# A change to a kernel

A Trainium2 kernel in raw Bass. Each change is traced through the code before it is run; then its result is given, and at the end why.

## The inputs

From the reference program:

~~~python
D_MODEL = 1024
BATCH = 1
SEQ = 1024
DEPTH = 1
DEC_BATCH = 1
DEC_SEQ = 32
PAST_LEN = 128
CHUNK = 64
PLE_DIM = 256
MIX_WIDTH = D_MODEL
CONV_CH = MIX_WIDTH // 2
POOL_CH = MIX_WIDTH - CONV_CH
CONV_K = 31
POOL_WINDOWS = (2, 4, 8, 16)
N_POOL_GROUPS = len(POOL_WINDOWS)
POOL_GROUP = POOL_CH // N_POOL_GROUPS
POOL_HIST = max(POOL_WINDOWS) - 1
IN_COLS = 2 * CONV_CH + POOL_CH
N_EXPERT_GROUPS = 4
EXPERTS_PER_GROUP = 8
N_EXPERTS = N_EXPERT_GROUPS * EXPERTS_PER_GROUP
TOP_K = 2
D_EXPERT = D_MODEL // 2
DISPATCH_BLOCK = 128
EPS = 1e-6
kernel_name = "hybrid_conv_pool_hmoe_stream_step"
~~~

The reference program's inputs, by name, type and shape:

~~~text
x_prompt: float32 [1, 1024, 1024]
x_sample: float32 [1, 32, 1024]
state_conv: float32 [1, 1, 30, 512]
state_pool: float32 [1, 1, 15, 512]
p_prompt: float32 [1, 1, 1024, 256]
p_sample: float32 [1, 1, 32, 256]
g_mix: float32 [1, 1024]
w_in: float32 [1, 1024, 1536]
w_dw: float32 [1, 31, 512]
b_dw: float32 [1, 512]
g_conv_ln: float32 [1, 512]
b_conv_ln: float32 [1, 512]
w_pw: float32 [1, 512, 512]
b_pw: float32 [1, 512]
w_pool: float32 [1, 4, 128, 128]
pool_scale: float32 [1, 512]
w_out: float32 [1, 1024, 1024]
g_ffn: float32 [1, 1024]
w_route_group: float32 [1, 1024, 4]
b_route_group: float32 [1, 4]
w_route_expert: float32 [1, 1024, 32]
b_route_expert: float32 [1, 32]
w_exp_gate: float32 [1, 32, 1024, 512]
w_exp_up: float32 [1, 32, 1024, 512]
w_exp_down: float32 [1, 32, 512, 1024]
g_ple: float32 [1, 1024]
w_ple_gate: float32 [1, 1024, 1024]
b_ple_gate: float32 [1, 1024]
w_ple_proj: float32 [1, 256, 1024]
g_final: float32 [1024]
~~~

## The kernel

This version passes the check below. Parts that the changes do not touch are left out, as marked.

~~~python
from contextlib import ExitStack
import concourse.bass as bass
from concourse import mybir
F32, F32R = mybir.dt.float32, mybir.dt.float32r
BF16, I32 = mybir.dt.bfloat16, mybir.dt.int32
ACT, ALU, AX = mybir.ActivationFunctionType, mybir.AluOpType, mybir.AxisListType
P = 128
D, SEQ, DEC, CH = 1024, 1024, 32, 512
PLE, TAPS, POOL_HIST, POOL_GROUPS = 256, 31, 15, 4
CONV_HIST = TAPS - 1
GROUPS, PER_GROUP, D_EXP = 4, 8, 512
EXPERTS = GROUPS * PER_GROUP
EPS = 1e-6
KD = D // P
KE = D_EXP // P
KC = CH // P
GAP = 32
SAMPLE = SEQ + GAP
TILES = (SAMPLE + DEC + P - 1) // P
ROWS = TILES * P
# ... lines 21 to 23 left out
assert GAP >= CONV_HIST
P_BDW, P_GLN, P_BLN, P_BPW, P_SCALE = TAPS, TAPS + 1, TAPS + 2, TAPS + 3, TAPS + 4
P_CHIST = TAPS + 5
# ... lines 27 to 38 stand in the diff
NEAREST = 1.5 * BLOCK * 2 ** 23
LATE = 4
def matmul3(pe, out, x_hi, x_lo, w_hi, w_lo, start, stop):
    pe.matmul(out, x_hi, w_hi, start=start, stop=False)
    pe.matmul(out, x_hi, w_lo, start=False, stop=False)
# ... lines 44 to 61 stand in the diff
    if type(n) is not int:
        eng.sem_inc(S.waits_met, 1)
    if type(n) is not int or n >= 3:
        eng.wait_ge(S.w_ready[s], n - 1)
    if type(n) is not int:
        eng.sem_inc(S.waits_met, 1)
# ... lines 68 to 88 stand in the diff
    for k, (dst, got) in enumerate(((S.room[0:2], S.y1_in), (S.room[2:4], S.y2_in))):
        pool.indirect_dma_start(out=dst[t % 2], out_offset=None, in_=S.y_rows[:, :],
                                in_offset=bass.IndirectOffsetOnAxis(ap=S.out_row[:, k, t:t + 1], axis=0)).then_inc(got[t % 2], 16)
def late_project(pe, S, t, ps, halves=(0, 1)):
    pe.wait_ge(S.proj_w_loaded, 32)
    for h in halves:
        for k in range(PLE // P):
            half = slice(h * 512, (h + 1) * 512)
# ... lines 97 to 99 left out
def late_leave(act, S, t, ps):
    act.wait_ge(S.late_projected, t - LATE + 1)
    act.activation(S.late_rows[t - LATE], ps, ACT.Copy).then_inc(S.late_left, 1)
# ... lines 103 to 120 left out
STEPS_BEFORE = tuple(sum(VEC_TAPS[:v]) - v for v in range(2 * KC))
# ... lines 122 to 127 left out
def front(nc, S, i):
# ... lines 129 to 136 left out
    with ExitStack() as ctx:
        sb = lambda n, s, d=F32, at=ctx: at.enter_context(nc.sbuf_tensor(n, s, d))
        sem = lambda n: S.stack.enter_context(nc.semaphore(n))
# ... lines 140 to 143 left out
        S.rstd_ffn = rstd2
# ... lines 145 to 151 left out
        with ExitStack() as first:
# ... lines 153 to 162 left out
            rows = sb("param_rows", [P_ALL, CH], F32, first)
# ... lines 164 to 193 left out
        x_loaded = [sem(f"x_loaded{j}") for j in range(3)]
        gain_loaded, par_loaded, const_set = sem("gain_loaded"), sem("par_loaded"), sem("const_set")
        squared, mean_ready, rstd_ready = S.squared[0], S.mean_ready[0], S.rstd_ready[0]
        norm_ready, turned, hi_ready, lo_ready = sem("norm_ready"), S.turned, S.hi_ready, S.lo_ready
        side_turned, side_left = sem("side_turned"), sem("side_left")
        w_loaded, w_hi_ready, w_split, z_ready = (
            {s: sem(f"{n}_{s}") for s in PARTS} for n in ("w_in_loaded", "w_in_hi_ready", "w_in_split", "z_ready"))
        inv_step = sem("inv_step")
        sig_ready, a_ready, a_whole, tail_read = S.sig_ready, sem("a_ready"), sem("a_whole"), sem("tail_read")
        conv_step, conv_done = sem("conv_step"), sem("conv_done")
        product_ready, product_added, taps_left = sem("product_ready"), sem("product_added"), sem("taps_left")
        u_left, u_whole, window_step, pool_done = sem("u_left"), sem("u_whole"), sem("window_step"), sem("pool_done")
        wo_loaded, wo_hi_ready, wo_split = [sem(f"w_out_loaded{h}") for h in range(2)], sem("w_out_hi_ready"), sem("w_out_split")
# ... lines 207 to 215 left out
        S.x2_stored, S.h2_stored = x2_stored, h2_stored
        last_ready, last_turned, last_left = sem("last_rows_ready"), sem("last_rows_turned"), sem("last_rows_left")
        taps_of = [(c, slice(0, SPLIT)) for c in range(KC)] + [(c, slice(SPLIT, COLS)) for c in range(KC)]
        with nc.Block(no_gpsimd_drain=True) as block:
# ... lines 220 to 327 left out
            def _(pool):
                pool.memset(S.ident[:, :], 0.0).then_inc(const_set, 1)
                pool.wait_ge(const_set, 1)
                pool.affine_select(out=S.ident[:, :], in_=S.ident[:, :], compare_op=ALU.not_equal, fill=1.0,
                                   base=0, pattern=[[-1, P]], channel_multiplier=1).then_inc(const_set, 1)
# ... lines 333 to 355 left out
                def add_taps(count):
                    for _ in range(count):
# ... lines 358 to 360 left out
                        of = lambda q: product[q % 2][:, 0:cols.stop - cols.start]
# ... lines 362 to 412 left out
            def _(act):
# ... lines 414 to 494 left out
                def o_to_hi(m, first, last):
# ... lines 496 to 499 left out
                    for n in range(first, last):
                        b, q = BLOCK_ORDER[n], m * BLOCKS + n
                        act.wait_ge(o_ready, q + 1)
                        of = o_hi[m % 2][:, (b + KC) % KD, 0:part_width[m]]
# ... lines 504 to 743 left out
            def _(dve):
# ... lines 745 to 773 left out
                def taps(count):
                    for _ in range(count):
# ... lines 776 to 780 left out
                        base = STEPS_BEFORE[v]
# ... lines 782 to 796 left out
                def window(c, e):
# ... lines 798 to 801 left out
                    src = u_ext if e == 0 else sums[(e - 1) % 2]
                    if e <= c:
                        d = 1 << e
                        first = 2 * d - 1
# ... lines 806 to 1109 left out
            def _(pe):
                def turn(t):
# ... lines 1112 to 1234 left out
                def out_products(t, h, ks=range(KD)):
# ... lines 1236 to 1242 left out
                    for k in ks:
                        of = slice(j * P, j * P + n)
# ... lines 1245 to 1362 left out
def tables(sb):
    T, E = TILES, EXPERTS
# ... lines 1365 to 1375 stand in the diff
    return t
def routing_tables(pool, S):
    T, E, t, made = TILES, EXPERTS, S.tables, S.tables_made
    iota = lambda out, pattern, base, step: pool.iota(out, pattern=pattern, base=base, channel_multiplier=step,
                                                      allow_small_or_imprecise_dtypes=True)
    iota(t.idx_off[:, :], [[1, E]], -E, 0)
# ... lines 1382 to 1397 stand in the diff
    pool.memset(t.tri[:, :], 1.0)
    pool.memset(t.ones[:, :], 1.0).then_inc(made, 1)
# ... lines 1400 to 1410 stand in the diff
        pool.affine_select(out=rows[:, :, T - 1], in_=rows[:, :, T - 1], compare_op=ALU.is_ge, fill=0.0,
                           base=-GAP, pattern=[[0, 2]], channel_multiplier=1).then_inc(made, 1)
    pool.wait_ge(made, 3 + FIXED)
    for rows in (t.valid, t.valid_by_block):
        pool.affine_select(out=rows[:, :, T - 1], in_=rows[:, :, T - 1], compare_op=ALU.is_ge, fill=0.0,
                           base=GAP + DEC - 1, pattern=[[0, 2]], channel_multiplier=-1)
    by_line = lambda lines, step: [[LINE * step, lines], [0, 2 * T], [step, LINE]]
    iota(t.experts[:, :, :, :], by_line(E // LINE, 1), 1, 0)
    iota(t.lanes[:, :, :, :], by_line(BLOCK // LINE, -1), 0, 0)
    iota(t.numbers[:, :, :, :], by_line(LINES, BLOCK), BLOCK, 0)
def routing(nc, S):
    T, E, G, C8 = TILES, EXPERTS, GROUPS, PER_GROUP
    with ExitStack() as ctx:
        sb = lambda n, s, d=F32: ctx.enter_context(nc.sbuf_tensor(n, s, d))
        sem = lambda n: S.stack.enter_context(nc.semaphore(n))
        bias, tab = S.route_bias, S.tables
# ... lines 1427 to 1430 left out
        row_parts = [sb(f"row_token_part{j}", [P, 2 * T, BLOCK], BF16) for j in range(2)]
        at_item = sb("at_item", [P, LINES, 2 * T, LINE], BF16)
# ... lines 1433 to 1436 left out
        eid, number = sb("eid", [P, 2, T]), sb("expert_number", [P, 2 * T, LINE], BF16)
        oh = sb("onehot", [P, E // LINE, 2 * T, LINE], BF16)
        ohs = sb("onehot_sum", [P, T, E], BF16)
        lines_of = lambda ap: ap.rearrange("p a (b j) -> p b a j", j=LINE)
        t32 = sb("t32", [P, E // LINE, 2 * T, LINE])
        count_col, key_col, key_row, place = sb("count_col", [P, 1]), sb("key_col", [P, 1]), sb("key_row", [P, E]), sb("place", [P, 1])
        above, spread_at, order = sb("above", [P, E]), sb("spread_at", [P, E]), sb("order", [P, 1])
        order_diag, at_order = sb("order_diag", [P, E]), sb("at_order", [P, E], BF16)
# ... lines 1445 to 1451 stand in the diff
        ps_tot = ctx.enter_context(nc.psum_tensor("ps_tot", [P, T, E], F32))
        ps_items = ctx.enter_context(nc.psum_tensor("ps_items", [P, LINES * LINE], F32))
        flat_tot = ps_tot[:, :, :].rearrange("p t n -> p (t n)")
# ... lines 1455 to 1460 stand in the diff
        ps_proj = ctx.enter_context(nc.psum_tensor("ps_proj", [P, D], F32))
        p_loaded, sample_loaded, proj_w_loaded = S.p_loaded, S.sample_loaded, S.proj_w_loaded
        p_turned, p_left, projected, proj_left = sem("p_turned"), sem("p_left"), sem("projected"), sem("proj_left")
# ... lines 1464 to 1470 stand in the diff
            def _(sp):
                def store(t):
                    sp.wait_ge(proj_left, 2 * t + 2)
                    sp.dma_start(S.proj_rows[t * P:(t + 1) * P, :], proj_out[t % SLOTS][:, :]).then_inc(proj_stored[t % SLOTS], 16)
                for s in PIECES:
                    piece_from(sp, S, s, S.work[s], slice(0, 1), S.first_loaded[s // DOWN[0]])
                sp.wait_ge(S.x2_stored[2], 16 * (T // 3))
                for t in range(LATE):
                    store(t)
# ... lines 1480 to 1485 stand in the diff
            @block.scalar
            def _(act):
                def leave_p(t):
# ... lines 1489 to 1492 left out
                    act.activation(out, ps_pt[t % 2][:, :, :], ACT.Copy).then_inc(p_left, 1)
                def leave_proj(t, halves=(0, 1)):
                    if t >= SLOTS:
                        act.wait_ge(proj_stored[t % SLOTS], t // SLOTS * 16)
                    for h in halves:
                        half = slice(h * 512, (h + 1) * 512)
                        act.wait_ge(projected, 2 * t + h + 1)
                        act.activation(proj_out[t % SLOTS][:, half], ps_proj[:, half], ACT.Copy).then_inc(proj_left, 1)
# ... lines 1501 to 1517 left out
            def _(pe):
# ... lines 1519 to 1539 left out
                def count_tokens():
                    for t in range(T):
                        pe.matmul(ps_count_col, ohs[:, t, :], tab.ones[:, 0:1], start=(t == 0), stop=(t == T - 1))
                    for t in range(T):
                        last = pe.matmul(ps_count_row, tab.ones[:, 0:E], ohs[:, t, :], start=(t == 0), stop=(t == T - 1))
                    last.then_inc(ranked, 1)
                def rank_tokens():
                    pe.matmul(ps_rank[:, :, :, :], tab.tri[:, :], lines_of(ohs[:, :, :]), start=True, stop=False)
                    for t in range(T - 1):
                        later = T - 1 - t
                        pe.matmul(ps_rank[:, :, t + 1:, :], tab.ones[:, :],
# ... lines 1551 to 1559 stand in the diff
                pe.wait_ge(proj_w_loaded, 16)
                project(0, 0)
# ... lines 1562 to 1576 left out
                pe.matmul(ps_ends, block_rows[0:E, :], tab.sums[0:E, E:], start=True, stop=True).then_inc(ranked, 1)
                pe.matmul(ps_expert, tab.expert_row[0:E, :], at_order[0:E, :], start=True, stop=True).then_inc(ranked, 1)
# ... lines 1579 to 1581 left out
                project(3, 0, (0,))
                pe.wait_ge(to_place, 1)
# ... lines 1584 to 1593 stand in the diff
            @block.vector
            def _(dve):
                links = [0]
                def step(ins):
                    links[0] += 1
                    ins.then_inc(chain, 1)
                    dve.wait_ge(chain, links[0])
                tt = lambda o, a, b, op: step(dve.tensor_tensor(o, a, b, op))
                ts = lambda o, a, s1, s2, o1, o2=None: step(
# ... lines 1603 to 1631 left out
                dve.sem_inc(to_rank, 1)
                tt(g4[:, :, :], lg[:, :, 0:G], bc(best[:, :].unsqueeze(2), [P, T, G]), ALU.subtract)
                tt(m2[:, :], m2[:, :], m1[:, :], ALU.subtract)
                dve.sem_inc(to_exp, 1)
# ... lines 1636 to 1646 left out
                dve.sem_inc(to_rank, 1)
# ... lines 1648 to 1652 left out
                dve.sem_inc(to_rank, 1)
                ts(tab.sums[0:E, E:2 * E], ps_order, order[0:E, :], float(BLOCK), ALU.is_ge, ALU.mult)
                ts(at_order[0:E, :], tab.idx[0:E, :], order[0:E, :], None, ALU.is_equal)
                dve.sem_inc(to_rank, 1)
# ... lines 1657 to 1669 left out
                dve.sem_inc(to_place, 1)
                tt(lines_of(row_parts[1][:, :, :]), at_row[:, :, :, :], of_lines(tab.tile_ids[:, :, :], BLOCK // LINE), ALU.mult)
                dve.sem_inc(to_place, 1)
                dve.wait_ge(ranked, 4)
                ends, total = ps_ends[:, 0:E], ps_ends[:, E:E + 1]
                ts(ended[:, :], ends, tab.own_lane[:, :], None, ALU.is_le)
                ts(n1[:, :], total, 1.0 / BLOCK, -1.0, ALU.mult, ALU.add)
                red(owner[:, :], ended[:, :], ALU.add)
# ... lines 1678 to 1692 stand in the diff
                step(dve.reciprocal(gw[:, :], gw[:, :]))
                ts(best[:, :], m2[:, :], 1.0, None, ALU.add)
                step(dve.reciprocal(best[:, :], best[:, :]))
                tt(S.gate[:, 0, :], best[:, :], gw[:, :], ALU.mult)
                tt(S.gate[:, 1, :], S.gate[:, 0, :], m2[:, :], ALU.mult)
def experts(nc, S, ple_gate, ple_proj, gains):
    with ExitStack() as ctx:
        sb = lambda n, s, d=F32: ctx.enter_context(nc.sbuf_tensor(n, s, d))
# ... lines 1701 to 1717 stand in the diff
        expert_of = lambda eng, i: eng.value_load(S.item_expert[0:1, bass.ds(i, 1)], min_val=0, max_val=EXPERTS - 1)
        side = [slice(j * BLOCK, (j + 1) * BLOCK) for j in range(SIDES)]
        share = lambda width, j: slice(j * width // SIDES, (j + 1) * width // SIDES)
        with nc.Block(no_gpsimd_drain=True) as block:
            @block.sync
            def _(sp):
                for s in PIECES:
                    load_piece(sp, S, s, 2, 1, slice(2, 3))
# ... lines 1726 to 1735 left out
                for rows, src, loaded in zip((S.g_ple_rows, S.b_ple_rows, S.g_final_rows), gains,
                                             (S.g_ple_loaded, S.ple_rows_loaded, S.ple_rows_loaded)):
                    sp.dma_start(rows[:, :], src.partition_broadcast(P)).then_inc(loaded, 16)
# ... lines 1739 to 1742 left out
                for s in range(4):
                    sp.wait_ge(w_ready[s], EXPERTS - 1)
                    sp.wait_ge(S.raw_loaded[s], LANDED[s] * (EXPERTS - 1))
                    sp.dma_start(S.raw[:, 1, s, :].rearrange("p (k n) -> p k n", n=D), ple_gate[:, 2 * s:2 * s + 2, :])\
                      .then_inc(S.raw_loaded[s], 16)
                for s in DOWN:
                    sp.wait_ge(w_ready[s], EXPERTS - 1)
# ... lines 1750 to 1752 left out
                sp.dma_start(S.x2_in[0], S.x2_rows[0:P, :]).then_inc(S.x2_loaded[0], 16)
            @block.gpsimd
# ... lines 1755 to 1761 stand in the diff
                gather(1)
                with pool.Fori(1, n_last) as i:
                    gather(i + 1)
                pool.wait_ge(S.ple_split, 4)
                pool.wait_ge(y_stored, n_last * 16 * SIDES + 32 * SIDES)
                pool.sem_inc(S.waits_met, 1)
                gather_y(pool, S, 0)
            @block.scalar
            def _(act):
                end = final_of(act)
                def take(now, before, slots, items):
# ... lines 1773 to 1783 stand in the diff
                def store_y(i, of=y):
                    act.wait_ge(y_left, i + 2)
                    for j in range(SIDES):
                        act.dma_start(S.y_rows[bass.ds(i * BLOCK, BLOCK), share(D, j)], of[side[j], :])\
                           .then_inc(y_stored, 16)
# ... lines 1789 to 1799 stand in the diff
                        if not final:
                            store_y(i - 1)
                    act.wait_ge(hid_turned, i + 1)
                    act.activation(h_t[:, :, :], ps_h[:, :, :], ACT.Copy).then_inc(ht_ready, 1)
                    if final:
                        store_y(i - 1)
                def gate_hi(s):
                    act.wait_ge(S.raw_loaded[s], LANDED[s] * (EXPERTS - 1) + 16)
                    act.wait_ge(w_ready[s], EXPERTS)
# ... lines 1809 to 1815 stand in the diff
                iteration(end, final=True)
# ... lines 1817 to 1823 left out
            def _(dve):
                end = final_of(dve)
                def take(now, before, slots, items):
# ... lines 1827 to 1843 stand in the diff
                iteration(end, final=True)
                for j in range(SLOTS):
                    dve.wait_ge(S.proj_stored[j], 16 * len(range(j, LATE, SLOTS)))
                for n, s in enumerate((0, 1)):
                    dve.wait_ge(S.raw_loaded[s], LANDED[s] * (EXPERTS - 1) + 16)
                    dve.wait_ge(w_ready[s], EXPERTS)
                    dve.tensor_copy(S.ple_hi[s][:, :], S.raw[:, 1, s, :]).then_inc(S.ple_split, 1)
                    dve.wait_ge(S.ple_split, 2 * n + 1)
                    dve.wait_ge(w_ready[DOWN[s]], EXPERTS)
# ... lines 1853 to 1855 left out
                    gate_lo(dve, S, s)
# ... lines 1857 to 1885 stand in the diff
                    for s in DOWN:
                        pe.wait_ge(w_ready[s], e + 1)
                        for k in range(2 * (s - DOWN[0]), 2 * (s - DOWN[0]) + 2):
                            w = work[s].rearrange("p (k n) -> p k n", k=2)[:, k % 2, :]
                            of, c = divmod(k, KE // SIDES)
# ... lines 1891 to 1912 stand in the diff
                down(end - 1, expert_of(pe, end - 1))
                turn_hid(end)
                down(end, EXPERTS - 1)
# ... lines 1916 to 1919 left out
def embedding_gate(nc, S, y_prompt, y_sample):
    T, LAST = TILES, TILES - 1
    halves = [slice(0, 512), slice(512, D)]
    whole = [slice(0, D)]
# ... lines 1924 to 1929 left out
    with ExitStack() as ctx:
        sb = lambda n, s, d=F32: ctx.enter_context(nc.sbuf_tensor(n, s, d))
        sem = lambda n: S.stack.enter_context(nc.semaphore(n))
# ... lines 1933 to 1940 left out
        psum = lambda n, s: ctx.enter_context(nc.psum_tensor(n, s, F32))
        ps_g, ps_h = [psum(f"ps_gate{j}", [P, D]) for j in range(2)], [psum(f"ps_h3t{j}", [P, KD, P]) for j in range(2)]
        ps_last = ps_h[1][:, :, :].rearrange("p k n -> p (k n)")
        y1_in, y2_in, out_stored = S.y1_in, S.y2_in, [sem(f"out_stored{j}") for j in range(2)]
        proj_loaded = S.proj_loaded
        x3_part, x3_ready, h3_ready, gates = (sem(n) for n in ("x3_part", "x3_ready", "h3_ready", "gates_ready"))
# ... lines 1947 to 1951 left out
        biased, scaled = sem("biased"), sem("scaled6")
        x4_ready, out_ready = sem("x4_ready"), sem("out_ready")
        loads_of = lambda t: t // 2 * 16 + 16
        def weights(part, k, half):
            return part[k // 2][:, (k % 2) * D + half.start:(k % 2) * D + half.stop]
        with nc.Block() as block:
            @block.sync
            def _(sp):
# ... lines 1960 to 1967 left out
                def store(t):
                    for j, cols in enumerate(cols_out(t)):
                        sp.wait_ge(out_ready, n_out(t, j))
                        dst = y_prompt[0, t * P:(t + 1) * P, cols] if t < LAST else y_sample[0, :, cols]
                        rows = slice(0, P) if t < LAST else slice(GAP, GAP + DEC)
                        sp.dma_start(dst, out[t % 2][rows, cols]).then_inc(out_stored[t % 2], 16)
# ... lines 1974 to 1987 left out
            def _(pool):
                def fetch(t):
# ... lines 1990 to 1993 left out
                    pool.sem_inc(S.waits_met, 1)
# ... lines 1995 to 2192 left out
def build(nc, i, o):
    S = Shared()
    S.x2_rows = nc.dram_tensor("x2_rows", [ROWS, D], F32).ap()
    S.h2_rows = nc.dram_tensor("h2_rows", [ROWS, D], F32).ap()
    S.proj_rows = nc.dram_tensor("proj_rows", [ROWS, D], F32).ap()
    S.y_rows = nc.dram_tensor("y_rows", [ITEMS * BLOCK, D], F32).ap()
    S.conv_p, S.pool_p, S.conv_s, S.pool_s = o["conv_p"], o["pool_p"], o["conv_s"], o["pool_s"]
    with ExitStack() as whole:
        S.stack = whole
        sb = lambda n, s, d=F32, at=whole: at.enter_context(nc.sbuf_tensor(n, s, d))
        S.ident, S.ones, S.minus_half = sb("ident", [P, P]), sb("ones", [P, P]), sb("minus_half", [P, 4])
        S.zero = sb("zero_rows", [P, P])
        S.route_bias = sb("route_bias", [P, GROUPS + EXPERTS])
        S.mix_w_loaded = whole.enter_context(nc.semaphore("mix_w_loaded"))
        S.p_cleared, S.p_loaded, S.sample_loaded, S.proj_w_loaded = (
            whole.enter_context(nc.semaphore(n)) for n in ("p_cleared", "p_loaded", "p_sample_loaded", "proj_w_loaded"))
        S.waits_met = whole.enter_context(nc.semaphore("waits_met"))
        S.routed = whole.enter_context(nc.semaphore("routed"))
        S.squared, S.mean_ready, S.rstd_ready = (
            [whole.enter_context(nc.semaphore(f"{n}{j}")) for j in range(2)] for n in ("squared", "mean_ready", "rstd_ready"))
        S.turned, S.hi_ready, S.lo_ready, S.sig_ready = (
            whole.enter_context(nc.semaphore(n)) for n in ("turned", "hi_ready", "lo_ready", "sig_ready"))
# ... lines 2215 to 2221 stand in the diff
        with ExitStack() as early:
            S.raw, weights = sb("raw_weights", [P, 2, 6, PIECE], F32, early), sb("weights", [P, 6, PIECE], F32, early)
# ... lines 2224 to 2230 stand in the diff
        region = sb("mixer", [P, 6 * PIECE], F32, mixer)
        at = [0]
        def part(width, *shape):
            flat = region[:, at[0]:at[0] + width * shape[0]]
            at[0] += width * shape[0]
            return flat.rearrange("p (k n) -> p k n", n=width)
        S.conv, S.pooled = part(COLS, KC), part(COLS, KC)
        S.w_pw, S.w_pool = part(CH, KC), part(P, KC)
        S.state_rows = region[0:90, at[0]:at[0] + CH]
        S.diag = [region[:, at[0] + CH + j * P:at[0] + CH + (j + 1) * P] for j in range(2)]
        assert at[0] + CH + 2 * P <= 6 * PIECE
        S.state_stored, S.y_cleared = (whole.enter_context(nc.semaphore(n)) for n in ("state_stored", "y_cleared"))
        S.room = [region[:, j * D:(j + 1) * D] for j in range(12)]
        S.w_in = i["w_in"][0].rearrange("(k p) n -> p k n", p=P)
        with ExitStack() as routed:
            S.route_bank = routed.enter_context(nc.psum_tensor("ps_route", [P, 512], F32))
            S.ps_route = S.route_bank[:, 0:TILES * (GROUPS + EXPERTS)].rearrange("p (t n) -> p t n", n=GROUPS + EXPERTS)
# ... lines 2248 to 2251 left out
            late_room, _ = sb("late_room", [P, 6 * PIECE]), sb("weights_and_tables", [P, 6 * PIECE + 2 * D + 64])
            S.room = [late_room[:, j * D:(j + 1) * D] for j in range(12)]
# ... lines 2254 to 2261 stand in the diff
            S.late_projected, S.late_left = whole.enter_context(nc.semaphore("late_projected")), whole.enter_context(nc.semaphore("late_left"))
            blocks = lambda w: w[0].rearrange("(k p) n -> p k n", p=P)
            S.proj_stored = [whole.enter_context(nc.semaphore(f"proj_stored{j}")) for j in range(SLOTS)]
            routing(nc, S)
        S.ple_lo += [sb(f"ple_lo{s}", [P, PIECE], F32R) for s in range(2, 4)]
        S.late_w, S.g_final_rows = sb("late_ple_proj", [P, PLE // P, D]), sb("g_final_rows", [P, D])
        S.late_rows = [w[:, h * D:(h + 1) * D] for w in S.work[3:6] for h in range(2)][0:TILES - LATE]
        S.ple_rows_loaded, S.g_ple_loaded = (whole.enter_context(nc.semaphore(n)) for n in ("ple_rows_loaded", "g_ple_loaded"))
        S.y1_in, S.y2_in = ([whole.enter_context(nc.semaphore(f"{n}{j}")) for j in range(2)] for n in ("y1_gathered", "y2_gathered"))
# ... lines 2271 to 2276 left out
def kernel(**inputs):
# ... lines 2278 to 2282 left out
    ins = {n: nc.dram_tensor(n, a.shape, mybir.dt.from_np(a.dtype), kind="ExternalInput").ap() for n, a in arrays.items()}
# ... lines 2284 to 2287 left out
~~~

## The check

Each version is built for the chip and then run in the instruction-level simulator with its race detector on. The run must end, and the outputs must be finite and agree with the reference within bounds. A version can fail by a data race, a semaphore race, a deadlock, NaN or inf, wrong values, a read of memory that it has not written, or a refusal by the build. The simulator fills memory that was never written with NaN and refuses most reads of bytes that still belong to an earlier tile. The race detector takes semaphore waits and drains, with what follows from them, as order. Queue order serves between TensorE's matmuls and transposes, except in the row-tile case below; on another engine it does not order a compute instruction's write after an earlier compute instruction's read, whatever the distance. It also counts as data races, when nothing orders them, two engines on one PSUM bank and 32-partition quadrant, reads included; two matmuls from different row tiles of one tiling mode into one bank and quadrant; and two Pool instructions in which different Q7 cores both read or both write the same 16 partitions, the cores being counted from each operand's start partition. A wait on an engine's compute instruction covers its earlier compute instructions. Most reads of SBUF or PSUM bytes last written under another tensor's name are refused, padding included.

## Change 1, to the kernel above

~~~diff
--- before.py
+++ after.py
@@ -27,12 +27,15 @@
 P_PHIST = P_CHIST + CONV_HIST
 P_ALL = P_PHIST + POOL_HIST
 BLOCK, SIDES = 64, P // 64
+QUAD = 32
+QUARTERS, TURNS = P // QUAD, BLOCK // QUAD
 MAX_BLOCKS = (SEQ + DEC + BLOCK - 1) // BLOCK
 MAX_EXTRA = 2 * (SEQ + DEC) // BLOCK
 ITEMS = EXPERTS + MAX_EXTRA
 PIECE = 2048
 SLOTS = 3
 FIXED = 3
+assert FIXED == QUARTERS - 1
 LINE = 8
 LINES = -(-ITEMS // LINE)
 FIRST = 1 << 22
@@ -44,18 +47,16 @@
     return pe.matmul(out, x_lo, w_hi, start=False, stop=stop)
 GU, DOWN = (0, 1, 2, 3), (4, 5)
 PIECES = GU + DOWN
-LANDED = (32, 32, 32, 32, 16, 16)
+LANDED = (16,) * len(PIECES)
+USED_AT = (0, 0, 1, 1, 2, 3)
 def piece_from(eng, S, s, dst, e, loaded):
     if s in GU:
-        rows = slice(2 * P * s, 2 * P * s + 2 * P)
-        for m in range(2):
-            eng.dma_start(dst.rearrange("p (k m n) -> p k m n", k=2, m=2)[:, :, m, :],
-                          S.w_experts[m][0, e, rows, :].rearrange("o (k p) n -> p (o k) n", p=P)).then_inc(loaded, 16)
+        h, m = divmod(s, 2)
+        src = S.w_experts[m][0, e, :, :].rearrange("o (p h c) n -> p (o h) (c n)", p=P, h=2)[:, h, :]
     else:
         first = 2 * P * (s - DOWN[0])
-        eng.dma_start(dst.rearrange("p (k n) -> p k n", k=2),
-                      S.w_experts[2][0, e, first:first + 2 * P, :].rearrange("o (k p) n -> p (o k) n", p=P))\
-           .then_inc(loaded, 16)
+        src = S.w_experts[2][0, e, first:first + 2 * P, :].rearrange("o (p k) n -> p (o k n)", p=P)
+    eng.dma_start(dst, src).then_inc(loaded, 16)
 def load_piece(eng, S, s, n, slot, e):
     if type(n) is not int or n >= 2:
         eng.wait_ge(S.raw_loaded[s], (n - 1) * LANDED[s])
@@ -68,21 +69,22 @@
     piece_from(eng, S, s, S.raw[:, slot, s, :], e, S.raw_loaded[s])
 def copy_piece(eng, S, n, s, items):
     eng.wait_ge(S.raw_loaded[s], n * LANDED[s])
-    eng.wait_ge(S.w_used[s], items)
+    eng.wait_ge(S.w_used[USED_AT[s]], items)
     raw = S.raw[:, bass.ds((n + 1) % 2, 1), s, :]
     copy = eng.copy if s in (0, 2, 4) else eng.tensor_copy
     copy(S.work[s][:, :], raw).then_inc(S.w_ready[s], 1)
 def gather_tokens(pool, S, i):
     if type(i) is int and i == 0:
-        ids = S.item_tokens[:, 0:1]
+        ids = [S.item_tokens[:, g, 0:1] for g in range(TURNS)]
     else:
-        ids = S.ids[:, :]
-        pool.tensor_copy(ids, S.item_tokens[:, bass.ds(i, 1)]).then_inc(S.ids_ready, 1)
+        pool.tensor_copy(S.ids[:, :], S.item_tokens[:, :, bass.ds(i, 1)].rearrange("p g o -> p (g o)")).then_inc(S.ids_ready, 1)
         pool.wait_ge(S.ids_ready, i)
         pool.sem_inc(S.waits_met, 1)
-    pool.indirect_dma_start(out=S.x_tokens[:, :], out_offset=None,
-                            in_=S.h2_rows.rearrange("t (h n) -> (t h) n", h=SIDES),
-                            in_offset=bass.IndirectOffsetOnAxis(ap=ids, axis=0)).then_inc(S.x_gathered, 16)
+        ids = [S.ids[:, g:g + 1] for g in range(TURNS)]
+    for g in range(TURNS):
+        pool.indirect_dma_start(out=S.x_tokens[:, g, :], out_offset=None,
+                                in_=S.h2_rows.rearrange("t (q n) -> (t q) n", q=QUARTERS),
+                                in_offset=bass.IndirectOffsetOnAxis(ap=ids[g], axis=0)).then_inc(S.x_gathered, 16)
 def gate_lo(dve, S, s):
     dve.tensor_tensor(S.ple_lo[s][:, :], S.raw[:, 1, s, :], S.ple_hi[s][:, :].bitcast(F32), ALU.subtract).then_inc(S.ple_split, 1)
 def gather_y(pool, S, t):
@@ -1365,11 +1367,11 @@
     t = Tables()
     t.idx_off, t.idx = sb("iota_less_32", [P, E]), sb("iota_experts", [P, E])
     t.limit, t.own_lane = sb("block_starts", [P, MAX_BLOCKS - 1]), sb("iota_lanes_by_block", [P, 1])
-    t.own_side, t.own_ids = sb("own_side", [P, 1]), sb("own_half_rows", [P, 1])
+    t.own_quarter, t.own_ids = sb("own_quarter", [P, 1]), sb("own_quarter_rows", [P, 1])
     t.spread, t.tie_row, t.tie_col = sb("spread_order", [P, E]), sb("tie_row", [P, E]), sb("tie_col", [P, 1])
     t.valid, t.valid_by_block, t.first_row = sb("valid_rows", [P, 2, T]), sb("valid_by_block", [P, 2, T]), sb("first_rows", [P, 2, T])
     t.sums = sb("sum_masks", [P, 2 * E + 1])
-    t.tile_ids, t.expert_row = sb("tile_half_rows", [P, 2 * T, LINE], BF16), sb("expert_row", [P, P], BF16)
+    t.tile_ids, t.expert_row = sb("tile_quarter_rows", [P, 2 * T, LINE], BF16), sb("expert_row", [P, P], BF16)
     t.tri, t.ones = sb("earlier", [P, P], BF16), sb("ones_b", [P, P], BF16)
     t.experts, t.lanes = (sb(name, [P, n // LINE, 2 * T, LINE], BF16) for name, n in (("experts_by_row", E), ("lanes_by_row", BLOCK)))
     t.numbers = sb("numbers_by_row", [P, LINES, 2 * T, LINE], BF16)
@@ -1382,16 +1384,16 @@
     iota(t.idx[:, :], [[1, E]], 0, 0)
     iota(t.limit[:, :], [[BLOCK, MAX_BLOCKS - 1]], BLOCK, 0)
     iota(t.own_lane[:, :], [[0, 1]], 0, BLOCK)
-    iota(t.own_ids[:, :], [[0, 1]], 0, SIDES)
+    iota(t.own_ids[:, :], [[0, 1]], 0, QUARTERS)
     iota(t.spread[:, 0:2], [[1, 2]], 0, 0)
     iota(t.spread[:, 2:].rearrange("p (a b) -> p a b", b=6), [[1, 5], [5, 6]], 2, 0)
     iota(t.tie_row[:, :], [[-1, E]], 0, 0)
     iota(t.tie_col[:, :], [[0, 1]], 0, -1)
-    iota(t.tile_ids.rearrange("p (k t) j -> p k t j", k=2), [[0, 2], [SIDES * P, T], [0, LINE]], 0, 0)
+    iota(t.tile_ids.rearrange("p (k t) j -> p k t j", k=2), [[0, 2], [QUARTERS * P, T], [0, LINE]], 0, 0)
     iota(t.expert_row[:, :], [[0, P]], 0, 1)
     pool.memset(t.valid[:, :, :], 1.0)
     pool.memset(t.valid_by_block[:, :, :], float(BLOCK))
-    pool.memset(t.own_side[:, :], 1.0)
+    pool.memset(t.own_quarter[:, :], float(QUARTERS - 1))
     pool.memset(t.first_row[:, :, 0:T - 1], 0.0)
     iota(t.first_row[:, :, T - 1], [[0, 2]], 0, 1)
     pool.memset(t.sums[:, 2 * E:], float(BLOCK))
@@ -1400,11 +1402,12 @@
     pool.wait_ge(made, 1)
     for e in range(FIXED):
         pool.memset(t.tie_row[:, e:e + 1], float(FIRST >> e))
+        quarter = QUARTERS - 1 - e
+        pool.affine_select(out=t.own_quarter[:, :], in_=t.own_quarter[:, :], compare_op=ALU.is_ge, fill=float(quarter - 1),
+                           base=-quarter * QUAD, pattern=[[0, 1]], channel_multiplier=1)
         pool.affine_select(out=t.tie_col[:, :], in_=t.tie_col[:, :], compare_op=ALU.not_equal, fill=float(FIRST >> e),
                            base=-e, pattern=[[0, 1]], channel_multiplier=1).then_inc(made, 1)
         pool.wait_ge(made, 2 + e)
-    pool.affine_select(out=t.own_side[:, :], in_=t.own_side[:, :], compare_op=ALU.is_ge, fill=0.0,
-                       base=-BLOCK, pattern=[[0, 1]], channel_multiplier=1)
     pool.affine_select(out=t.tri[:, :], in_=t.tri[:, :], compare_op=ALU.is_gt, fill=0.0,
                        base=0, pattern=[[1, P]], channel_multiplier=-1)
     for rows in (t.valid, t.valid_by_block):
@@ -1445,7 +1448,10 @@
         block_rows, over, blocks_of = sb("block_rows", [P, P]), sb("over", [P, MAX_BLOCKS - 1]), sb("blocks_of", [P, 1])
         slot, nearest, kept = sb("slot", [P, 2 * T]), sb("slot_block", [P, 2 * T]), sb("row_if_none", [P, 2, T])
         row, item = sb("row_in_item", [P, 2 * T, LINE], BF16), sb("item_of_row", [P, 2 * T, LINE], BF16)
-        tokens_low, out_rows = sb("item_tokens_low", [P, ITEMS]), sb("out_rows_low", [P, 2 * T])
+        flat = t32[:, :, :, :].rearrange("p b a j -> p (b a j)")
+        item_list, tokens_low = flat[0:BLOCK, 0:ITEMS], flat[:, P:P + TURNS * ITEMS].rearrange("p (g i) -> p g i", g=TURNS)
+        quarters = S.x_tokens[:, :, 0:P]
+        out_rows = sb("out_rows_low", [P, 2 * T])
         ended, owner, n1 = sb("ended", [P, E]), sb("owner", [P, 1]), sb("n1", [P, 1])
         owners = sb("owner_columns", [P, P])
         ps_rank = ctx.enter_context(nc.psum_tensor("ps_rank", [P, E // LINE, T, LINE], F32))
@@ -1455,6 +1461,7 @@
         ps_count_col, ps_count_row = flat_tot[0:E, 0:1], flat_tot[0:E, E:2 * E]
         ps_order, ps_ends = flat_tot[0:E, 2 * E:3 * E], flat_tot[:, 4 * E:5 * E + 1]
         ps_expert = S.route_bank[:, 0:E]
+        ps_ids = ps_rank[:, :, :, :].rearrange("p b t j -> p (b t j)")[:, 0:TURNS * ITEMS].rearrange("p (g i) -> p g i", g=TURNS)
         KP = PLE // P
         p_t = [sb(f"p_turned{j}", [P, KP, P]) for j in range(2)]
         ps_pt = [ctx.enter_context(nc.psum_tensor(f"ps_pt{j}", [P, KP, P], F32)) for j in range(2)]
@@ -1464,7 +1471,7 @@
         proj_stored = S.proj_stored
         exp_ready = sem("exp_ready")
         chain, to_exp, to_rank, ranked = sem("route_chain"), sem("to_exp"), sem("to_rank"), sem("ranked")
-        to_place, placed = sem("to_place"), sem("placed")
+        to_place, placed, quarters_set = sem("to_place"), sem("placed"), sem("quarters_set")
         bc = lambda ap, shape: ap.to_broadcast(shape)
         with nc.Block(no_gpsimd_drain=True) as block:
             @block.sync
@@ -1480,6 +1487,10 @@
                 sp.wait_ge(S.y_cleared, 16 * (ITEMS * BLOCK // P - EXPERTS * BLOCK // P) + 16)
             @block.gpsimd
             def _(pool):
+                for g in range(TURNS):
+                    copied = pool.tensor_copy(quarters[:, g, :].rearrange("p (q b) -> p q b", b=QUAD),
+                                              S.ident[:, g * QUAD:(g + 1) * QUAD].unsqueeze(1).to_broadcast([P, QUARTERS, QUAD]))
+                copied.then_inc(quarters_set, 1)
                 pool.wait_ge(S.h2_stored[0], 16 * ((T + 1) // 2))
                 pool.wait_ge(S.tokens_ready, 1)
                 gather_tokens(pool, S, 0)
@@ -1551,9 +1562,8 @@
                                   ohs[:, t, :].rearrange("p (b j) -> p b j", j=LINE).unsqueeze(2).to_broadcast([P, E // LINE, later, LINE]), start=False, stop=False)
                 def list_tokens(j):
                     for a in range(2 * T):
-                        for h in range(SIDES):
-                            last = pe.matmul(ps_items[h * BLOCK:(h + 1) * BLOCK, :], row_parts[j][:, a, :], at_item[:, :, a, :],
-                                             start=(j == 0 and a == 0), stop=(j == 1 and a == 2 * T - 1))
+                        last = pe.matmul(ps_items[0:BLOCK, :], row_parts[j][:, a, :], at_item[:, :, a, :],
+                                         start=(j == 0 and a == 0), stop=(j == 1 and a == 2 * T - 1))
                     return last
                 turn_p(0)
                 turn_p(1)
@@ -1584,10 +1594,15 @@
                 list_tokens(0)
                 pe.wait_ge(to_place, 2)
                 list_tokens(1).then_inc(placed, 1)
+                pe.wait_ge(to_place, 3)
+                pe.matmul(flat_tot[:, 0:ITEMS + 1], owners[:, :], S.ident[:, 0:ITEMS + 1], start=True, stop=True).then_inc(placed, 1)
+                pe.wait_ge(to_place, 4)
+                pe.wait_ge(quarters_set, 1)
+                for g in range(TURNS):
+                    last = pe.matmul(ps_ids[:, g, :], quarters[0:BLOCK, g, :], item_list[:, :], start=True, stop=True)
+                last.then_inc(placed, 1)
                 project(3, 0, (1,))
                 turn_p(4)
-                pe.wait_ge(to_place, 3)
-                pe.matmul(flat_tot[:, 0:ITEMS + 1], owners[:, :], S.ident[:, 0:ITEMS + 1], start=True, stop=True).then_inc(placed, 1)
                 project(3, 1)
                 for t in range(5, T):
                     turn_p(t)
@@ -1678,15 +1693,17 @@
                 step(dve.tensor_copy(owners[:, :], bc(owner[:, :], [P, P])))
                 dve.sem_inc(to_place, 1)
                 dve.wait_ge(placed, 1)
-                ts(tokens_low[:, :], ps_items[:, 0:ITEMS], tab.own_side[:, :], None, ALU.add)
-                step(dve.tensor_copy(S.item_tokens[:, :], tokens_low[:, :]))
-                dve.sem_inc(S.tokens_ready, 1)
+                step(dve.tensor_copy(item_list[:, :], ps_items[0:BLOCK, 0:ITEMS]))
+                dve.sem_inc(to_place, 1)
                 step(dve.tensor_copy(S.last_item[:, :], n1[:, :]))
                 tt(out_rows[:, :], slot[:, :], kept[:, :, :].rearrange("p k t -> p (k t)"), ALU.add)
+                dve.wait_ge(placed, 3)
+                ts(tokens_low[:, :, :], ps_ids, tab.own_quarter[:, :], None, ALU.add)
+                step(dve.tensor_copy(S.item_tokens[:, :, :], tokens_low[:, :, :]))
+                dve.sem_inc(S.tokens_ready, 1)
                 step(dve.tensor_copy(S.out_row[:, :, :].rearrange("p k t -> p (k t)"), out_rows[:, :]))
                 dve.wait_ge(ranked, 5)
                 step(dve.tensor_copy(S.expert_at[:, :], ps_expert))
-                dve.wait_ge(placed, 2)
                 step(dve.tensor_copy(S.item_expert[:, :], flat_tot[:, 0:ITEMS + 1]))
                 dve.wait_ge(exp_ready, 2)
                 red(gw[:, :], g4[:, :, :], ALU.add)
@@ -1701,17 +1718,17 @@
         sem = lambda n: S.stack.enter_context(nc.semaphore(n))
         work, w_ready, w_used = S.work, S.w_ready, S.w_used
         x = S.x_tokens
-        x_t = sb("x_turned", [P, KD // SIDES, P])
+        x_t = sb("x_turned", [P, KD, BLOCK])
         act_g, hid = sb("act_gate", [P, D_EXP // SIDES]), sb("hidden", [P, D_EXP // SIDES])
         h_t = sb("h_turned", [P, KE // SIDES, P])
         y, y_end = sb("y_tile", [P, D // SIDES]), sb("y_tile_end", [P, D // SIDES])
         psum = lambda n, s: ctx.enter_context(nc.psum_tensor(n, s, F32))
-        ps_x, ps_gu = psum("ps_x", [P, KD // SIDES, P]), psum("ps_gate_up", [P, 2, D_EXP // SIDES])
+        ps_gu = psum("ps_gate_up", [P, 2, D_EXP // SIDES])
         ps_h, ps_y = psum("ps_h", [P, KE, P])[:, 0:KE // SIDES, :], psum("ps_y", [P, D // SIDES])
         ps_late = [psum(f"ps_late{j}", [P, D])[:, :] for j in range(2)]
         S.ps_late = ps_late[1]
         x_gathered = S.x_gathered
-        x_turned, xt_ready = sem("x_turned"), sem("xt_ready")
+        x_turned = sem("x_turned")
         silu_ready, hid_ready, hid_turned, ht_ready = (sem(n) for n in ("silu_ready", "hid_ready", "hid_turned", "ht_ready"))
         y_left, y_stored = sem("y_left"), sem("y_stored")
         final_of = lambda eng: eng.value_load(S.last_item[0:1, 0:1], min_val=EXPERTS - 1, max_val=ITEMS - 1)
@@ -1755,7 +1772,7 @@
             def _(pool):
                 n_last = final_of(pool)
                 def gather(i):
-                    pool.wait_ge(S.x_gathered, i * 16)
+                    pool.wait_ge(S.x_gathered, i * 16 * TURNS)
                     pool.wait_ge(x_turned, i)
                     pool.sem_inc(S.waits_met, 1)
                     gather_tokens(pool, S, i)
@@ -1773,11 +1790,8 @@
                     with act.If(now != before):
                         for s in slots:
                             copy_piece(act, S, now, s, items)
-                def leave_x(i):
-                    act.wait_ge(x_turned, i + 1)
-                    act.activation(x_t[:, :, :], ps_x[:, :, :], ACT.Copy).then_inc(xt_ready, 1)
                 def leave_y(i, to=y):
-                    act.wait_ge(w_used[DOWN[1]], i + 1)
+                    act.wait_ge(w_used[USED_AT[DOWN[1]]], i + 1)
                     if to is y:
                         act.wait_ge(y_stored, i * 16 * SIDES + 16 * SIDES)
                     act.activation(to[:, :], ps_y[:, :], ACT.Copy).then_inc(y_left, 1)
@@ -1789,11 +1803,12 @@
                 def iteration(i, first=False, final=False):
                     e = 0 if first else expert_of(act, i)
                     if not final:
-                        take(expert_of(act, i + 1), e, GU[0::2], i + 1)
-                    act.wait_ge(w_used[GU[3]], i + 1)
+                        later = expert_of(act, i + 1)
+                        take(later, e, GU[0:1], i + 1)
+                    act.wait_ge(w_used[USED_AT[GU[3]]], i + 1)
                     act.activation(act_g[:, :], ps_gu[:, 0, :], ACT.Silu).then_inc(silu_ready, 1)
                     if not final:
-                        leave_x(i + 1)
+                        take(later, e, GU[2:3], i + 1)
                     if not first:
                         take(e, expert_of(act, i - 1), DOWN[0:1], i)
                         leave_y(i - 1)
@@ -1809,7 +1824,6 @@
                     act.activation(S.ple_hi[s][:, :], S.raw[:, 1, s, :], ACT.Copy).then_inc(S.ple_hi_ready, 1)
                 act.sem_inc(y_left, 1)
                 act.sem_inc(y_stored, 16 * SIDES)
-                leave_x(0)
                 iteration(0, first=True)
                 with act.Fori(1, end) as i:
                     iteration(i)
@@ -1827,17 +1841,25 @@
                     with dve.If(now != before):
                         for s in slots:
                             copy_piece(dve, S, now, s, items)
+                def turn_x(i):
+                    dve.wait_ge(x_gathered, i * 16 * TURNS + 16 * TURNS)
+                    for g in range(TURNS):
+                        turn = dve.transpose(x_t[:, :, g * QUAD:(g + 1) * QUAD], x[:, g, :].rearrange("p (e c) -> p c e", c=KD))
+                    turn.then_inc(x_turned, 1)
                 def iteration(i, first=False, final=False):
                     e = 0 if first else expert_of(dve, i)
                     if not final:
                         later = expert_of(dve, i + 1)
                         take(later, e, GU[1:2], i + 1)
                     dve.wait_ge(silu_ready, i + 1)
-                    dve.tensor_tensor(hid[:, :], ps_gu[:, 1, :], act_g[:, :], ALU.mult).then_inc(hid_ready, 1)
+                    dve.tensor_tensor(hid[:, :].rearrange("p (c n) -> p c n", c=2), ps_gu[:, 1, :].rearrange("p (n c) -> p c n", c=2),
+                                      act_g[:, :].rearrange("p (n c) -> p c n", c=2), ALU.mult).then_inc(hid_ready, 1)
                     if not final:
+                        turn_x(i + 1)
                         take(later, e, GU[3:4], i + 1)
                     if not first:
                         take(e, expert_of(dve, i - 1), DOWN[1:2], i)
+                turn_x(0)
                 iteration(0, first=True)
                 with dve.Fori(1, end) as i:
                     iteration(i)
@@ -1857,29 +1879,26 @@
             @block.tensor
             def _(pe):
                 end = final_of(pe)
-                def turn_x(i):
-                    pe.wait_ge(x_gathered, i * 16 + 16)
-                    for k in range(KD // SIDES):
-                        last = pe.transpose(ps_x[:, k, :], x[:, k * P:(k + 1) * P], S.ident[:, :])
-                    last.then_inc(x_turned, 1)
                 def gate_up(i, e, first=False):
-                    pe.wait_ge(xt_ready, i + 1)
+                    pe.wait_ge(x_turned, i + 1)
                     if not first:
                         pe.wait_ge(hid_ready, i)
                     if first:
                         pe.wait_ge(S.first_loaded[0], sum(LANDED[s] for s in GU))
-                    for s in GU:
-                        if first:
-                            pe.sem_inc(w_ready[s], 1)
-                        else:
-                            pe.wait_ge(w_ready[s], e + 1)
-                        for k in (2 * s, 2 * s + 1):
-                            w = work[s].rearrange("p (k m n) -> p k m n", k=2, m=2)[:, k % 2, :, :]
-                            of, c = divmod(k, KD // SIDES)
+                    for h in range(2):
+                        pair = slice(2 * h, 2 * h + 2)
+                        for s in GU[pair]:
+                            if first:
+                                pe.sem_inc(w_ready[s], 1)
+                            else:
+                                pe.wait_ge(w_ready[s], e + 1)
+                        w = S.weights[:, pair, :].rearrange("p m (c n) -> p m c n", n=D_EXP)
+                        for c in range(KD // 2):
+                            k = h * (KD // 2) + c
                             for j in range(SIDES):
-                                last = pe.matmul(ps_gu[side[j], :, :], x_t[:, c, side[of]], w[:, :, share(D_EXP, j)],
+                                last = pe.matmul(ps_gu[side[j], :, :], x_t[:, k, :], w[:, :, c, share(D_EXP, j)],
                                                  start=(k == 0), stop=(k == KD - 1))
-                        last.then_inc(w_used[s], 1)
+                        last.then_inc(w_used[h], 1)
                 def down(i, e):
                     pe.wait_ge(ht_ready, i + 1)
                     pe.wait_ge(y_left, i + 1)
@@ -1891,22 +1910,19 @@
                             for j in range(SIDES):
                                 last = pe.matmul(ps_y[side[j], :], h_t[:, c, side[of]], w[:, share(D, j)],
                                                  start=(k == 0), stop=(k == KE - 1))
-                        last.then_inc(w_used[s], 1)
+                        last.then_inc(w_used[USED_AT[s]], 1)
                 def turn_hid(i):
                     pe.wait_ge(hid_ready, i + 1)
                     for k in range(KE // SIDES):
                         last = pe.transpose(ps_h[:, k, :], hid[:, k * P:(k + 1) * P], S.ident[:, :])
                     last.then_inc(hid_turned, 1)
-                turn_x(0)
                 gate_up(0, 0, first=True)
-                turn_x(1)
                 turn_hid(0)
                 pe.wait_ge(S.first_loaded[1], sum(LANDED[s] for s in DOWN))
                 for s in DOWN:
                     pe.sem_inc(w_ready[s], 1)
                 with pe.Fori(1, end) as i:
                     gate_up(i, expert_of(pe, i))
-                    turn_x(i + 1)
                     down(i - 1, expert_of(pe, i - 1))
                     turn_hid(i)
                 gate_up(end, EXPERTS - 1)
@@ -2215,7 +2231,7 @@
         S.proj_loaded = [whole.enter_context(nc.semaphore(f"proj_loaded{j}")) for j in range(2)]
         S.x2_loaded = [whole.enter_context(nc.semaphore(f"x2_loaded{j}")) for j in range(3)]
         S.raw_loaded, S.w_ready, S.w_used = (
-            [whole.enter_context(nc.semaphore(f"{n}{s}")) for s in PIECES] for n in ("raw_loaded", "w_ready", "w_used"))
+            [whole.enter_context(nc.semaphore(f"{n}{s}")) for s in range(k)] for n, k in (("raw_loaded", 6), ("w_ready", 6), ("w_used", 4)))
         S.ple_hi_ready, S.ple_split = (whole.enter_context(nc.semaphore(n)) for n in ("ple_hi_ready", "ple_split"))
         S.w_experts = (i["w_exp_gate"], i["w_exp_up"], i["w_exp_down"])
         S.par = sb("par", [P, KC, P_ALL])
@@ -2224,7 +2240,7 @@
             with ExitStack() as tabled:
                 S.tables = tables(lambda n, s, d=F32: sb(n, s, d, tabled))
             S.g_ple_rows, S.b_ple_rows = (sb(n, [P, D], F32, early) for n in ("g_ple_rows", "b_ple_rows"))
-        S.work = [weights[:, s, :] for s in PIECES]
+        S.weights, S.work = weights, [weights[:, s, :] for s in PIECES]
         S.first_loaded = [whole.enter_context(nc.semaphore(f"first_{n}_loaded")) for n in ("gate_up", "down")]
         S.tables_made = whole.enter_context(nc.semaphore("tables_made"))
         mixer = whole.enter_context(ExitStack())
@@ -2254,8 +2270,8 @@
             S.x2_in, S.proj_in = S.room[8:10], S.room[10:12]
             S.gate, S.out_row = sb("gates", [P, 2, TILES]), sb("out_rows", [P, 2, TILES], I32)
             S.last_item, S.item_expert = sb("last_item", [P, 1], I32), sb("item_expert", [P, ITEMS + 1], I32)
-            S.item_tokens, S.expert_at = sb("item_tokens", [P, ITEMS], I32), sb("expert_at", [P, EXPERTS], I32)
-            S.ids, S.x_tokens = sb("token_ids", [P, 1], I32), sb("x_tokens", [P, D // SIDES])
+            S.item_tokens, S.expert_at = sb("item_tokens", [P, TURNS, ITEMS], I32), sb("expert_at", [P, EXPERTS], I32)
+            S.ids, S.x_tokens = sb("token_ids", [P, TURNS], I32), sb("x_tokens", [P, TURNS, D // QUARTERS])
             S.ids_ready, S.tokens_ready, S.x_gathered = (
                 whole.enter_context(nc.semaphore(n)) for n in ("ids_ready", "tokens_ready", "x_gathered"))
             S.p_late = sb("p_late", [P, TILES - LATE, PLE // P, P])
~~~

### Trace

1. Hunks in order.
- Constants: QUAD=32, QUARTERS=4, TURNS=2, LANDED all 16, USED_AT=(0,0,1,1,2,3).
- `piece_from`: one DMA per piece, new row order.
- `copy_piece`: waits on `w_used[USED_AT[s]]`.
- `gather_tokens`: two quarter-row gathers into `x_tokens[:, g, :]`.
- Tables: `own_quarter`, ids scaled by 4.
- Routing: `item_list` and `tokens_low` inside `t32`, `quarters` inside `x_tokens`, `ps_ids` inside `ps_rank`, semaphore `quarters_set`, `to_place` up to 4, `placed` up to 3.
- Experts: `ps_x`, `leave_x` and `xt_ready` go; `turn_x` moves to the Vector engine; `hid` is written permuted; `gate_up` works in two halves; there are 4 `w_used`.
- Build: new shapes of `item_tokens`, `ids`, `x_tokens`; `S.weights` kept.

2. Weight layout. GU piece s has h=s//2, m=s%2, and partition p holds rows 8p+4h+c, c=0..3, 4*512=2048 values. `w = S.weights[:, pair, :]` as "p m (c n)" gives, for k=4h+c, row 8p+k of gate and up. Down piece s holds rows 256(s-4)+2p+k. Destination and source are both [128, 2048].

3. Token side. `x[32q+b, g, 8e+c]` is token 32g+b, column 256q+8e+c. The Vector transpose works on 32x32 blocks, both dims multiples of 32: input block [32 partitions, e] for each c goes to `x_t[32q+e, c, 32g+b]`. With p=32q+e the column is 8p+c, the row order of step 2. The Trainium skill does not say how a three-dimensional strided pattern is split, but the innermost run is exactly 32, so streaming order gives eight whole blocks.

4. Hidden order. Side j holds hidden features 256j+n. The write "p (n c) -> p c n" puts feature 256j+2n+c at column 128c+n. After `turn_hid`, `h_t[p, c, side[of]]` is feature 256of+2p+c. In `down`, k=2of+c reads piece 4+of, slice c: row 256of+2p+c. Equal. One input is PSUM and one SBUF, which is legal.

5. Are the index values right? `own_ids`=4p ≤ 508 is 7 significant bits times 4, exact in BF16; `tile_ids`=512t is exact. `quarters[p, g, 32q+b]`=ident[p, 32g+b], so `ps_ids[32q+b, g, i]`=`item_list[32g+b, i]`. `own_quarter` starts at 3; the selects leave 2 below 96, 1 below 64, 0 below 32: p//32. Each select is followed by a `made` increment and the wait `2 + e`, so the in-place chain is ordered; the total before `wait_ge(made, 3 + FIXED)` stays 1+3+2=6.

6. Aliases. ITEMS=32+33=65. `t32` has 576 columns; `item_list` uses 0..64 and `tokens_low` 128..257. `ps_rank` has 288 columns and `ps_ids` takes 130 of one bank. Two start=True matmuls share the bank, but neither accumulates later; the second clears bits, not data. `quarters` bytes are written and read under the name `x_tokens`.

7. Routing semaphores. The PE reaches to_place≥3 after issuing ranked 4 and 5; the Vector engine needs only ranked≥4 for to_place 3, so it comes. Vector then takes placed≥1, copies `item_list`, raises to_place to 4; PE issues the id matmuls after `quarters_set`; placed becomes 3. No cycle. Do engines meet in a bank? Vector reads `ps_items` while PE may write `ps_tot`; the `owners` product in `ps_tot` is read after placed≥3, and the id matmuls write `ps_rank` only after to_place 4. Gather 0 overwrites `quarters` after `tokens_ready`, which follows placed 3.

8. Gather counts. Each item adds 32. `gather(1)` waits 32 and x_turned≥1; `turn_x(0)` waits 32. Middle i: Pool waits 32i and x_turned≥i, copies `ids`, issues two DMAs; Vector waits 32i+32, the full count of every gather so far. Last: `turn_x(end)` in iteration end-1 meets gather(end) from Pool's last trip. `ids_ready` reaches i at gather i.

9. Is `x_t` overwritten while PE reads it? `turn_x(i+1)` stands after `dve.wait_ge(silu_ready, i + 1)`, and that Silu follows `w_used[1]`≥i+1, raised by the last matmul of `gate_up(i)`. `hid` is a different tensor. PE's `x_turned` wait i+1 is satisfied by the second transpose, which covers the first.

10. Weight copies. Pieces 0 and 1 wait `w_used[0]`, raised after both were read through k=3; 2 and 3 wait `w_used[1]`; 4 and 5 wait indices 2 and 3. ACT at trip i: piece 0, Silu, piece 2, piece 4 (w_used[2]≥i), leave y. PE: `gate_up(i)`, `down(i-1)`, `turn_hid(i)`. `down(i-1)` needs old down pieces, not the new ones, so no cycle. First loads: 64 and 32, matching the sums.

11. Pool now writes `x_tokens` before `pool.wait_ge(S.h2_stored[0], ...)`. Could a store from the front stage still be reading those bytes? The last even-tile h2 store is indeed waited for only afterwards, and `x_tokens` lies above `weights_and_tables`, where front tensors may have lain. The tensors behind the stores are in left-out lines, so this stays open.

12. Removing `ps_x` moves the following PSUM tensors down one bank: gate_up 0, h 1, y 2, late 3-4 and 5-6 rather than 6-7. `S.ps_late` is kept beyond this stage, and the next stage puts `ps_h[0]` on banks 4-5, `ps_h[1]` on 6-7. If the late projection is still read there, it now meets `ps_h[0]` too. Its use and waits are left out. Total PSUM shrinks, so space is no problem.

13. Inner size-1 merge "p g o -> p (g o)" has steps 65 and 1; the old "(o k)" merge likewise joined a size-1 dim with an unrelated step, so this form is plausible to build.

14. The printed lines agree in layout, counts and order. The riskiest new access is the early Pool write of `quarters` (step 11), with the `S.ps_late` shift beside it; no printed line closes either fully, nor does any show a fault. The riskiest access that can be decided, `turn_x(i+1)` over `x_t`, is closed by `dve.wait_ge(silu_ready, i + 1)`. The forecast is a pass, with a data race as the main alternative.

Verdict before the run: it passes the check (chance of passing: 64 in 100).

### Result

The version passed the check. It also gave the right result on a Trainium2 chip.

## Why change 1 passed

A near version failed with a data race:

~~~text
RaceCondition: Serialization hazard (Pool instruction with Q7 core 2 writing SBUF partitions 32-47 then Pool instruction with Q7 core 0 writing SBUF partitions 32-47): the earlier instruction is Pool instruction #163 and engine Pool is only synchronized with Pool instructions through #147 when the current instruction issues; two Q7 cores both reading, or both writing, the same 16 SBUF partitions at the same time can corrupt data and hang the Pool engine (seen on trn2 hardware). Make the Pool engine wait for the earlier instruction's completion before it issues the current one.
Earlier instruction:
[cut]
~~~

From that version to this one (the hunks that bear on the fault; 6 others are left out):

~~~diff
--- before.py
+++ after.py
@@ -1394,9 +1394,5 @@
     pool.memset(t.valid[:, :, :], 1.0)
     pool.memset(t.valid_by_block[:, :, :], float(BLOCK))
-    for g in range(TURNS):
-        pool.tensor_copy(t.quarters[:, g, :].rearrange("p (q b) -> p q b", b=QUAD),
-                         S.ident[0:BLOCK, g * QUAD:(g + 1) * QUAD].unsqueeze(1).to_broadcast([BLOCK, QUARTERS, QUAD]))
-    for q in range(QUARTERS):
-        pool.memset(t.own_quarter[q * QUAD:(q + 1) * QUAD, :], float(q))
+    pool.memset(t.own_quarter[:, :], float(QUARTERS - 1))
     pool.memset(t.first_row[:, :, 0:T - 1], 0.0)
     iota(t.first_row[:, :, T - 1], [[0, 2]], 0, 1)
@@ -1407,4 +1403,7 @@
     for e in range(FIXED):
         pool.memset(t.tie_row[:, e:e + 1], float(FIRST >> e))
+        quarter = QUARTERS - 1 - e
+        pool.affine_select(out=t.own_quarter[:, :], in_=t.own_quarter[:, :], compare_op=ALU.is_ge, fill=float(quarter - 1),
+                           base=-quarter * QUAD, pattern=[[0, 1]], channel_multiplier=1)
         pool.affine_select(out=t.tie_col[:, :], in_=t.tie_col[:, :], compare_op=ALU.not_equal, fill=float(FIRST >> e),
                            base=-e, pattern=[[0, 1]], channel_multiplier=1).then_inc(made, 1)
~~~

The easiest place to break is how `own_quarter` gets its four values. Each 32-partition quarter needs its own number, and the near version wrote them with `pool.memset(t.own_quarter[q * QUAD:(q + 1) * QUAD, :], float(q))`.

The rule comes from the message and the description of the check: two Pool instructions in which different Q7 cores both read or both write the same 16 partitions need a wait or an explicit drain between them, and cores are counted from the operand's start partition. At q=1 the operand starts at 32, so core 0 writes 32-47. An earlier write starting at partition 0 gives those partitions to core 2. The message does not name the pair; likely they are a `t.quarters` copy just before and the q=1 memset. The Trainium skill agrees that consecutive Pool instructions are no barrier between cores.

The passing version writes `pool.memset(t.own_quarter[:, :], float(QUARTERS - 1))` and then three full-height `affine_select` calls, so core k always serves the same 16 partitions. The `quarters` copies and the `tie_col` selects also start at partition 0. Values depend on in-place order, which `pool.wait_ge(made, 1)` and `pool.wait_ge(made, 2 + e)` give: 3, then 2 below 96, 1 below 64, 0 below 32.

The trace in hindsight. The forecast was right. Step 5 came closest: it recounted the selects to p//32 and the `made` total to 6, which hold. But it tested only values and order, never which Q7 core writes which partitions, so the risk in the near version was not closed. Steps 11 and 12 rested on left-out lines and a guess at placement; the clean run shows no race over the early `quarters` write or `S.ps_late`. Step 3's block order for the strided transpose, which the skill leaves open, is supported by the correct result in the simulator and on the chip, as is the merge in step 13.

To carry over. When a change makes Pool fill part of the partitions, compare each operand's start partition with that of the Pool writes still unwaited for: a start at 32 gives core 0 the 16 partitions that core 2 serves from a start at 0.
